# A change to a kernel

A Trainium2 kernel in Tile. Each change is traced through the code before it is run; then its result is given, and at the end why.

## The inputs

From the reference program:

~~~python
D_MODEL = 1024
BATCH = 1
SEQ = 1024
DEPTH = 2
CTX_LEN = 256
GRID_W = 64
HEAD_DIM = 64
N_HEADS = D_MODEL // HEAD_DIM
CONV_CH = D_MODEL // 2
FOURIER_CH = D_MODEL // 2
FOURIER_GROUP = 64
CONV_WIDTH = 3
WIN_ROWS = 8
WIN_COLS = 16
D_FF = 4 * D_MODEL
N_MOD = 6
EPS = 1e-6
kernel_name = "hybrid_conv_fourier_natten_dit_trunk"
_drawn_inputs = setup_inputs
def setup_inputs(seed: int = 0) -> dict:
    key = jax.random.key(seed)
    ks = jax.random.split(key, 20)
    n_even = (DEPTH + 1) // 2
    n_odd = DEPTH // 2
    f32 = jnp.float32
    def nrm(k, shape, s):
        return jax.random.normal(k, shape, f32) * s
    return {
        "x": nrm(ks[0], (BATCH, SEQ, D_MODEL), 1.0),
        "c": nrm(ks[1], (BATCH, D_MODEL), 1.0),
        "ctx": nrm(ks[2], (BATCH, CTX_LEN, D_MODEL), 1.0),
        "c_ctx": nrm(ks[3], (D_MODEL,), 1.0),
        "ada_w": nrm(ks[4], (DEPTH, D_MODEL, N_MOD * D_MODEL), 0.5 * D_MODEL ** -0.5),
        "ada_b": nrm(ks[5], (DEPTH, N_MOD * D_MODEL), 0.02),
        "norm_mix_g": 1.0 + nrm(ks[6], (DEPTH, D_MODEL), 0.02),
        "norm_mlp_g": 1.0 + nrm(ks[7], (DEPTH, D_MODEL), 0.02),
        "mlp_w1": nrm(ks[8], (DEPTH, D_MODEL, D_FF), D_MODEL ** -0.5),
        "mlp_w2": nrm(ks[9], (DEPTH, D_FF, D_MODEL), D_FF ** -0.5),
        "ab_w_in": nrm(ks[10], (n_even, D_MODEL, 3 * CONV_CH + FOURIER_CH), D_MODEL ** -0.5),
        "ab_conv_w": nrm(ks[11], (n_even, CONV_WIDTH, CONV_CH), CONV_WIDTH ** -0.5),
        "ab_w_out": nrm(ks[12], (n_even, CONV_CH + FOURIER_CH, D_MODEL), (CONV_CH + FOURIER_CH) ** -0.5),
        "na_w_qkv": nrm(ks[13], (n_odd, D_MODEL, 3 * N_HEADS * HEAD_DIM), D_MODEL ** -0.5),
        "na_q_g": 1.0 + nrm(ks[14], (n_odd, HEAD_DIM), 0.02),
        "na_k_g": 1.0 + nrm(ks[15], (n_odd, HEAD_DIM), 0.02),
        "na_rpb": nrm(ks[16], (n_odd, N_HEADS, 2 * WIN_ROWS - 1, 2 * WIN_COLS - 1), 0.1),
        "na_w_out": nrm(ks[17], (n_odd, N_HEADS * HEAD_DIM, D_MODEL), (N_HEADS * HEAD_DIM) ** -0.5),
    }
def setup_inputs(seed=0):
    import zlib
    import numpy as np
    out = dict(_drawn_inputs(seed))
    spreads = {}
    factors = {'ctx': 25.504,
     'norm_mix_g': 5.741,
     'norm_mlp_g': 36.92,
     'na_q_g': 200.0,
     'na_k_g': 200.0,
     'na_rpb': 200.0,
     'c_ctx': 8.0,
     'na_w_qkv': 8.0,
     'na_w_out': 8.0}
    for name, (base, spread) in spreads.items():
        noise = np.random.default_rng([zlib.crc32(name.encode()), seed]).standard_normal(out[name].shape)
        drawn = base * np.exp(spread * noise) if base else spread * noise
        out[name] = __import__('jax').numpy.asarray(drawn.astype(out[name].dtype))
    for name, factor in factors.items():
        out[name] = (out[name] * factor).astype(out[name].dtype)
    return out
~~~

## The kernel

This version passes the check below. Parts that the changes do not touch are left out, as marked.

~~~python
from contextlib import ExitStack
import concourse.bass as bass
import concourse.tile as tile
from concourse import mybir
from concourse.masks import make_identity
from concourse._compat import with_exitstack
F32 = mybir.dt.float32
F32R = mybir.dt.float32r
BF16 = mybir.dt.bfloat16
AF = mybir.ActivationFunctionType
ALU = mybir.AluOpType
AX = mybir.AxisListType
PSUM = bass.MemoryType.PSUM
DRAM = bass.MemoryType.DRAM
P = 128
D = 1024
DT = 8
NLAT = 1024
NCTX = 256
NTOK = NLAT + NCTX
EPS = 1e-6
CHUNKS = [(0, 512, 0), (512, 512, 0), (1024, 256, 1)]
BIG = -1.0e38
def rev(ap2d, hi, lo):
    if lo == 0:
        return ap2d[:, hi::-1]
    return ap2d[:, hi:lo - 1:-1]
@with_exitstack
def trunk(ctx: ExitStack, tc, x_t, cx_t, vecs, cc, ada, ada_t, w_in, w_out_2, w_out_4, mlp_w1, mlp_w2, w_qkv, na_w_out_2, na_w_out_4, bias_pad,
          dft_lat, dft_ctx, dft_ch, att_mask, out):
    nc = tc.nc
    PE, ACT, DVE, POOL, SP = nc.tensor, nc.scalar, nc.vector, nc.gpsimd, nc.sync
    pp = ctx.enter_context(tc.tile_pool(name="pp", bufs=1))
    wp = ctx.enter_context(tc.tile_pool(name="wp", bufs=4))
    psp = ctx.enter_context(tc.tile_pool(name="psp", bufs=8, space=PSUM))
    dr = ctx.enter_context(tc.tile_pool(name="dr", bufs=1, space=DRAM))
    def bank():
        return psp.tile([P, 512], F32, tag="ps", name="ps")
    waiting = []
    fillers = []
    def after(n, fn):
        waiting.append([n, fn])
    def tick(fill=0):
        for w in waiting:
            w[0] -= 1
        while waiting and min(w[0] for w in waiting) <= 0:
            k = min(range(len(waiting)), key=lambda a: waiting[a][0])
            waiting.pop(k)[1]()
        for _ in range(fill):
            if fillers:
                fillers.pop(0)()
    def flush():
        while waiting or fillers:
            tick(1)
    ident = pp.tile([P, P], F32, name="ident")
    make_identity(nc, ident)
    ones = pp.tile([P, P], F32, name="ones")
    POOL.memset(ones, 1.0)
    def transpose(dst, src, rows=P):
        PE.transpose(dst, src, ident[:rows, :rows])
    vec = pp.tile([P, 160], F32, name="vec")
    SP.dma_start(vec, vecs)
    def ada_bias(l):
        return vec[:, 48 * l:48 * l + 48]
    def gain(which, l):
        return vec[:, 96 + 16 * which + 8 * l:96 + 16 * which + 8 * l + 8]
    def conv_tap(w, j):
        return vec[:, 144 + 4 * w + j:144 + 4 * w + j + 1]
    mods = [pp.tile([P, 48, 2], F32, name=f"mods{l}") for l in range(2)]
    gtile = [[pp.tile([P, DT, 2], F32, name=f"g{l}{k}") for k in range(2)] for l in range(2)]
    ctx5 = ExitStack()
    bp = ctx5.enter_context(tc.tile_pool(name="bigp", bufs=1))
    x_all = [(pp if i < 2 else bp).tile([P, DT, w], F32, name=f"xT{i}") for i, (_, w, _) in enumerate(CHUNKS)]
    xT = [[x_all[i][:, d, :] for i in range(3)] for d in range(DT)]
    slot, ntmp = [NTOK], [4]
    def big(name, dt=F32R):
        return bp.tile([P, slot[0]], dt, tag="big", name=name, bufs=24)
    def tmp(dt=F32):
        return bp.tile([P, 512], dt, tag="tmp", name="tmp", bufs=ntmp[0])
    def keep():
        return bp.tile([P, 512], F32, tag="ny", name="ny", bufs=3)
    cond, th = tmp()[:, 0:16], tmp()[:, 0:16]
    ACT.activation(th, vec[:, 128:144], AF.Tanh, scale=0.5)
    DVE.scalar_tensor_tensor(out=cond, in0=th, scalar=1.0, in1=vec[:, 128:144], op0=ALU.add, op1=ALU.mult)
    ACT.activation(th[:, 0:1], ones[:, 0:1], AF.Abs_reciprocal_sqrt)
    condT = bp.tile([P, DT, 32], F32, tag="ny", name="condT", bufs=3)
    POOL.memset(condT, 0.0)
    for s in range(2):
        DVE.tensor_scalar(out=condT[:, :, s], in0=cond[:, 8 * s:8 * s + 8], scalar1=0.5, scalar2=None, op0=ALU.mult)
    cond_d = dr.tile([2, D], F32, name="cond_d")
    row, rth = tmp()[0:16, 0:P], tmp()[0:16, 0:P]
    SP.dma_start(row, cc)
    ACT.activation(rth, row, AF.Tanh, scale=0.5)
    DVE.scalar_tensor_tensor(out=rth, in0=rth, scalar=1.0, in1=row, op0=ALU.add, op1=ALU.mult)
    DVE.tensor_scalar(out=rth, in0=rth, scalar1=0.5, scalar2=None, op0=ALU.mult)
    SP.dma_start(cond_d.rearrange("s (k p) -> (s k) p", p=P), rth)
    qk_gain = pp.tile([P, 2], F32, name="qk_gain")
    DVE.tensor_scalar(out=qk_gain[:, 0:1], in0=vec[:, 156:157], scalar1=0.125, scalar2=None, op0=ALU.mult)
    DVE.tensor_copy(qk_gain[:, 1:2], vec[:, 157:158])
    ada_next, ada_raw = [], []
    def ada_issue():
        l, m, kq, dh = ada_next.pop(0)
        raw = wp.tile([P, D], F32, tag="wraw", name="raw", bufs=3)
        SP.dma_start(raw, ada_t[l, m, kq, dh])
        ada_raw.append((l, m, kq, dh, raw))
    def ada_half(m, hf):
        raws = []
        for q in range(4):
            raw = big("araw", F32)[:, 0:D]
            SP.dma_start(raw.rearrange("p (k n) -> p k n", k=2),
                         ada[m, 2 * q:2 * q + 2, :, 512 * hf:512 * hf + 512].rearrange("k p n -> p k n"))
            raws.append(raw)
        def products():
            pa = bank()
            for kt in range(DT):
                for j in range(4):
                    o = 512 * (kt % 2) + j * P
                    PE.matmul(pa[32 * j:32 * j + 32, 0:P], lhsT=condT[:, kt, :], rhs=raws[kt // 2][:, o:o + P],
                              start=(kt == 0), stop=(kt == DT - 1), skip_group_check=True)
            sb = tmp()
            ACT.copy(sb[:, 0:P], pa[:, 0:P])
            pt = bank()
            transpose(pt[:, 0:P], sb[:, 0:P])
            o = 8 * m + 4 * hf
            DVE.tensor_tensor(
                out=mods[0][:, o:o + 4, :], in0=pt[:, 0:P].rearrange("p (j s) -> p j s", s=32)[:, :, 0:2],
                in1=ada_bias(0)[:, o:o + 4].unsqueeze(2).broadcast_to([P, 4, 2]), op=ALU.add)
            if m == 1:
                make_gain(0, 0, 4 * hf, 4 * hf + 4)
        return products
    def make_gain(l, k, d0=0, d1=DT):
        DVE.scalar_tensor_tensor(
            out=gtile[l][k][:, d0:d1, :], in0=mods[l][:, 24 * k + 8 + d0:24 * k + 8 + d1, :], scalar=1.0,
            in1=gain(k, l)[:, d0:d1].unsqueeze(2).broadcast_to([P, d1 - d0, 2]), op0=ALU.add, op1=ALU.mult)
    cond_b = bp.tile([P, 2, 256], F32, name="cond_b")
    junk = bp.tile([P, 256], BF16, name="junk")
    parts = bp.tile([P, 4, DT, 2], F32, name="parts")
    in_cond = []
    def ada_cond(kq):
        if in_cond != [kq]:
            in_cond[:] = [kq]
            SP.dma_start(cond_b, cond_d[:, kq * 256:kq * 256 + 256].unsqueeze(0).broadcast_to([P, 2, 256]))
    def ada_step():
        l, m, kq, dh, raw = ada_raw.pop(0)
        for d in range(4):
            for s in range(2):
                DVE.tensor_tensor_reduce(out=junk, in0=raw[:, d * 256:d * 256 + 256], in1=cond_b[:, s, :], op0=ALU.mult,
                                         op1=ALU.add, scale=1.0, scalar=0.0, accum_out=parts[:, kq, 4 * dh + d, s:s + 1])
        if ada_raw:
            ada_cond(ada_raw[0][2])
        if (kq, dh) == ada_last(m):
            mm = mods[l][:, 8 * m:8 * m + 8, :]
            DVE.tensor_tensor(out=parts[:, 0:2], in0=parts[:, 0:2], in1=parts[:, 2:4], op=ALU.add)
            DVE.tensor_tensor(out=mm, in0=parts[:, 0], in1=parts[:, 1], op=ALU.add)
            DVE.tensor_tensor(out=mm, in0=mm, in1=ada_bias(l)[:, 8 * m:8 * m + 8].unsqueeze(2).broadcast_to([P, DT, 2]), op=ALU.add)
            if m % 3 == 1:
                make_gain(l, m // 3)
    def ada_order(m):
        return [(kq, dh) for kq in (range(4) if m % 2 == 0 else range(3, -1, -1)) for dh in range(2)]
    def ada_last(m):
        return ada_order(m)[-1]
    def ada_filler():
        if ada_raw:
            ada_step()
        if ada_next:
            ada_issue()
            if len(ada_raw) == 1:
                ada_cond(ada_raw[0][2])
    def split_act(dst_hi, dst_lo, src, lo_eng):
        ACT.copy(dst_hi, src)
        lo_eng.tensor_tensor(out=dst_lo, in0=src, in1=dst_hi.bitcast(F32), op=ALU.subtract)
    def pieces(src, n):
        raw = wp.tile([P, D], F32, tag="wraw", bufs=3, name="raw")
        SP.dma_start(raw[:, 0:512 * n], src)
        ws = []
        for i in range(n):
            w = wp.tile([P, 1024], F32R, tag="wsp", name="wsp")
            split_act(w[:, 0:512], w[:, 512:1024], raw[:, 512 * i:512 * i + 512], POOL)
            ws.append(w)
        return ws
    plan = []
    ready = []
    def plan_dense(w, ms):
        plan.append([(w[m], 2) for m in ms])
    def plan_partial(w):
        for m in range(w.shape[0]):
            plan.append([(w[m], 1)])
    def ahead(live):
        while plan and live + sum(len(u) for u in ready) + sum(n for _, n in plan[0]) <= 4:
            ready.append([w for a in plan.pop(0) for w in pieces(*a)])
    def take():
        if not ready:
            ready.append([w for a in plan.pop(0) for w in pieces(*a)])
        u = ready.pop(0)
        ahead(len(u))
        return u
    def mm3(ps, whi, wlo, ahi, alo, first, last):
        PE.matmul(ps, lhsT=whi, rhs=ahi, start=first, stop=False)
        PE.matmul(ps, lhsT=whi, rhs=alo, start=False, stop=False)
        PE.matmul(ps, lhsT=wlo, rhs=ahi, start=False, stop=last)
    def dense(pcs, ci, ahi, alo, ks=(0, DT), ps=None):
        off, w, _ = CHUNKS[ci]
        if ps is None:
            ps = bank()
        for kt in range(*ks):
            pc = pcs[kt // 4]
            q = kt % 4
            mm3(ps[:, :w], pc[:, q * P:q * P + P], pc[:, 512 + q * P:512 + q * P + P],
                ahi[kt][:, off:off + w], alo[kt][:, off:off + w], kt == 0, kt == DT - 1)
        return ps
    def residual(ps, dt, ci, l, k):
        s = CHUNKS[ci][2]
        DVE.scalar_tensor_tensor(out=xT[dt][ci], in0=ps, scalar=mods[l][:, 24 * k + 16 + dt, s:s + 1],
                                 in1=xT[dt][ci], op0=ALU.mult, op1=ALU.add)
    def partial_groups(ahi, alo, l, k, cis, kt, done=None, lag=0):
        nm = 512 // (kt * P)
# ... lines 217 to 219 left out
        def run(m, ci, lo_k, hi_k):
            off, w, _ = CHUNKS[ci]
            if m % nm == 0 and ("m", m // nm) not in state:
                state["m", m // nm] = take()[0]
            pc = state["m", m // nm]
            if (m, ci) not in state:
                state[m, ci] = bank()
            ps = state[m, ci]
            for q in range(lo_k, hi_k):
                o = q * n + (m % nm) * P
                mm3(ps[:, :w], pc[:, o:o + P], pc[:, 512 + o:512 + o + P],
                    ahi[q][:, off:off + w], alo[q][:, off:off + w], q == 0, q == kt - 1)
            if hi_k == kt:
                residual(ps[:, :w], m, ci, l, k)
                if done:
                    done(m, ci)
        order = [(m, ci) for m in range(DT) for ci in cis]
        for i, (m, ci) in enumerate(order):
            if i < lag:
                out_.append(lambda m=m, ci=ci: run(m, ci, 0, kt - 1))
# ... lines 240 to 245 left out
    def rsqrt_newton(v, y, t):
        ACT.activation(y, v, AF.Abs_reciprocal_sqrt)
        DVE.scalar_tensor_tensor(out=t, in0=y, scalar=-0.5, in1=y, op0=ALU.mult, op1=ALU.mult)
        DVE.tensor_tensor(out=t, in0=t, in1=v, op=ALU.mult)
        DVE.scalar_tensor_tensor(out=y, in0=t, scalar=1.5, in1=y, op0=ALU.add, op1=ALU.mult)
    class Norm:
        def __init__(self, l, k, hi, lo, room=None):
            self.l, self.k, self.hi, self.lo = l, k, hi, lo
            self.acc, self.y = {}, {}
            self.room = room or (lambda ci, which: keep())
        def square(self, dt, ci):
            w = CHUNKS[ci][1]
            if dt == 0:
                self.acc[ci] = self.room(ci, 0)
                ACT.activation(self.acc[ci][:, :w], xT[dt][ci], AF.Square)
                return
            sq = tmp()
            ACT.activation(sq[:, :w], xT[dt][ci], AF.Square)
            DVE.tensor_tensor(out=self.acc[ci][:, :w], in0=self.acc[ci][:, :w], in1=sq[:, :w], op=ALU.add)
        def stat(self, ci, ps=None):
            w = CHUNKS[ci][1]
            if ps is None:
                ps = bank()
                PE.matmul(ps[:, :w], lhsT=ones, rhs=self.acc[ci][:, :w], start=True, stop=True)
            v, y, t = tmp(), self.room(ci, 1), tmp()
            DVE.tensor_scalar(out=v[:, :w], in0=ps[:, :w], scalar1=1.0 / D, scalar2=EPS, op0=ALU.mult, op1=ALU.add)
            rsqrt_newton(v[:, :w], y[:, :w], t[:, :w])
            self.y[ci] = y
        def out(self, dt, ci):
            off, w, s = CHUNKS[ci]
            g = gtile[self.l][self.k][:, dt, s:s + 1]
            sh = mods[self.l][:, 24 * self.k + dt, s:s + 1]
            y = self.y[ci]
            a = tmp()
            hs = self.hi[dt][:, off:off + w]
            ls = self.lo[dt][:, off:off + w]
            if dt % 2 == 0:
                DVE.scalar_tensor_tensor(out=a[:, :w], in0=xT[dt][ci], scalar=g, in1=y[:, :w], op0=ALU.mult, op1=ALU.mult)
                ACT.activation(hs, a[:, :w], AF.Identity, bias=sh)
                DVE.scalar_tensor_tensor(out=ls, in0=a[:, :w], scalar=sh, in1=hs.bitcast(F32), op0=ALU.add, op1=ALU.subtract)
            else:
                POOL.tensor_tensor(out=a[:, :w], in0=xT[dt][ci], in1=y[:, :w], op=ALU.mult)
                ACT.activation(a[:, :w], a[:, :w], AF.Identity, bias=sh, scale=g)
                ACT.copy(hs, a[:, :w])
                DVE.tensor_tensor(out=ls, in0=a[:, :w], in1=hs.bitcast(F32), op=ALU.subtract)
        def all_out(self, ci):
            for dt in range(DT):
                self.out(dt, ci)
        def start(self, ci):
            self.stat(ci)
            self.all_out(ci)
    plan_dense(w_in, [0, 4])
    plan_dense(w_in, [8])
    for j in range(1, 4):
        for g in range(3):
            plan_dense(w_in, [4 * g + j])
        if j == 2:
            plan_partial(w_out_2[0])
    for t in range(4):
        plan_dense(w_in, [12 + t])
    plan_partial(w_out_2[1])
    plan_partial(w_out_4)
    plan_partial(w_out_4)
    def plan_mlp(l):
        for fc in range(8):
            if fc == 0:
                plan_dense(mlp_w1[l], [0, 1])
                plan_dense(mlp_w1[l], [2])
                plan_dense(mlp_w1[l], [3])
            else:
                for f in range(4):
                    plan_dense(mlp_w1[l], [4 * fc + f])
            plan_partial(mlp_w2[l, fc])
            if fc == 7:
                plan_partial(mlp_w2[l, fc])
    plan_mlp(0)
    def load_x(ci):
        off, w, s = CHUNKS[ci]
        src = (x_t[:, off:off + w] if s == 0 else cx_t).rearrange("(a p) t -> p a t", p=P)
        for q in range(0, DT, 4):
            SP.dma_start(x_all[ci][:, q:q + 4, :], src[:, q:q + 4, :])
    def sums(ci):
        off, w, _ = CHUNKS[ci]
        acc = sq0[:, off:off + w]
        for dt in range(DT):
            if dt == 0:
                ACT.activation(acc, xT[dt][ci], AF.Square)
                continue
            sq = big("sq", F32)[:, 0:w]
            ACT.activation(sq, xT[dt][ci], AF.Square)
            DVE.tensor_tensor(out=acc, in0=acc, in1=sq, op=ALU.add)
        ps = bank()
        PE.matmul(ps[:, :w], lhsT=ones, rhs=acc, start=True, stop=True)
        return ps
    h_hi = [big(f"hh{d}") for d in range(DT)]
    h_lo = [big(f"hl{d}") for d in range(DT)]
    sq0 = big("sq0", F32)
    y0 = big("y", F32)
    norm = Norm(0, 0, h_hi, h_lo, lambda ci, which: y0[:, CHUNKS[ci][0]:CHUNKS[ci][0] + CHUNKS[ci][1]])
    first = [ada_half(m, 0) for m in (1, 0)]
    for ci in range(2):
        load_x(ci)
    ahead(0)
    load_x(2)
    first[0]()
    first[1]()
    first += [ada_half(m, 1) for m in (1, 0)]
    ada_next.extend((0, m) + o for m in range(2, 6) for o in ada_order(m))
    fillers.extend([ada_filler] * 33)
    y_hi, y_lo = [], []
    axs = {}
    def evac_x(j, ci, ps):
        off, w, _ = CHUNKS[ci]
        if ci == 0:
            axs[j] = big("ax", F32)
        ACT.copy(axs[j][:, off:off + w], ps[:, :w])
    def evac_c(j, ci, ps):
        off, w, _ = CHUNKS[ci]
        ax = axs[j]
        DVE.tensor_tensor(out=ax[:, off:off + w], in0=ps[:, :w], in1=ax[:, off:off + w], op=ALU.mult)
    def conv(j):
        ax, cv = axs[j], big("cv", F32)
        for o, n in ((0, NLAT), (NLAT, NCTX)):
            POOL.tensor_scalar(out=cv[:, o:o + n], in0=ax[:, o:o + n], scalar1=conv_tap(1, j), scalar2=0.0, op0=ALU.mult, op1=ALU.add)
            DVE.scalar_tensor_tensor(out=cv[:, o + 1:o + n], in0=ax[:, o:o + n - 1], scalar=conv_tap(0, j),
                                     in1=cv[:, o + 1:o + n], op0=ALU.mult, op1=ALU.add)
            DVE.scalar_tensor_tensor(out=cv[:, o:o + n - 1], in0=ax[:, o + 1:o + n], scalar=conv_tap(2, j),
                                     in1=cv[:, o:o + n - 1], op0=ALU.mult, op1=ALU.add)
        return cv
    def evac_b(j, ci, ps, cv, yh, yl):
        off, w, _ = CHUNKS[ci]
        cs_ = cv[:, off:off + w]
        DVE.tensor_tensor(out=cs_, in0=ps[:, :w], in1=cs_, op=ALU.mult)
        split_act(yh[:, off:off + w], yl[:, off:off + w], cs_, POOL)
    for j in range(4):
        if j == 0:
            pcs = take()
            open_ = {}
            for hf in range(2):
                if hf:
                    first[2]()
                    first[3]()
                for ci in range(3):
                    if hf == 0:
                        norm.stat(ci, sums(ci))
                    for dt in range(4 * hf, 4 * hf + 4):
                        norm.out(dt, ci)
                    for g, ev in ((0, evac_x), (1, evac_c)):
                        ps = dense(pcs[2 * g:2 * g + 2], ci, h_hi, h_lo, (4 * hf, 4 * hf + 4), open_.get((ci, g)))
                        open_[ci, g] = ps
                        if hf:
                            ev(0, ci, ps)
        else:
            for ev in (evac_x, evac_c):
                pcs = take()
                for ci in range(3):
                    ps = dense(pcs, ci, h_hi, h_lo)
                    ev(j, ci, ps)
                    tick(ci < 2)
        pcs = take()
        cv = conv(j)
        yh, yl = big("yh"), big("yl")
        for ci in range(3):
            ps = dense(pcs, ci, h_hi, h_lo)
            evac_b(j, ci, ps, cv, yh, yl)
            tick(ci < 2)
        y_hi.append(yh)
        y_lo.append(yl)
        if j == 2:
            for g in partial_groups(y_hi[0:2], y_lo[0:2], 0, 0, (0, 1, 2), 2):
                g()
                tick()
    fT = []
    for t in range(4):
        pcs = take()
        f = big("fT", F32)
        for ci, (off, w, s) in enumerate(CHUNKS):
            ps = dense(pcs, ci, h_hi, h_lo)
            ACT.copy(f[:, off:off + w], ps[:, :w])
            tick(ci < 2)
        fT.append(f)
    flush()
    fc_ = keep()
    alt = fc_[:, 296:298]
    POOL.memset(alt[:, 0:1], 1.0 / 32)
    POOL.memset(alt[:, 1:2], -1.0 / 32)
    alt_c = fc_[:, 298:300]
    POOL.memset(alt_c[:, 0:1], 1.0 / 16)
    POOL.memset(alt_c[:, 1:2], -1.0 / 16)
    chm = fc_[:, 0:256]
    SP.dma_start(chm, dft_ch)
    ex = fc_[:, 256:272].rearrange("p (a b) -> p a b", b=4)
    pr2 = fc_[:, 272:280].rearrange("p (a b) -> p a b", b=2)
    fold, cs = [], []
    def fold_tile(t):
        f = fT[t]
        fo = big("fold", F32)
        for base, n, eo, oo in ((0, 1024, 0, 512), (1024, 256, 1024, 1152)):
            hn = n // 2
            fwd = f[:, base + 1:base + hn]
            bwd = rev(f, base + n - 1, base + hn + 1)
            DVE.tensor_tensor(out=fo[:, eo + 1:eo + hn], in0=fwd, in1=bwd, op=ALU.add)
            DVE.tensor_tensor(out=fo[:, oo + 1:oo + hn], in0=fwd, in1=bwd, op=ALU.subtract)
            ACT.copy(fo[:, eo:eo + 1], f[:, base:base + 1])
            POOL.memset(fo[:, oo:oo + 1], 0.0)
        DVE.tensor_reduce(out=pr2[:, t, :], in_=f[:, 0:1024].rearrange("p (n two) -> p two n", two=2), axis=AX.X, op=ALU.add)
        ACT.copy(ex[:, t, 0:1], f[:, 512:513])
        ACT.copy(ex[:, t, 2:3], f[:, 1152:1153])
        DVE.tensor_tensor(out=ex[:, t, 1:2], in0=pr2[:, t, 0:1], in1=pr2[:, t, 1:2], op=ALU.subtract)
        ACT.copy(ex[:, t, 3:4], f[:, 512:513])
        fold.append(fo)
    def tables(n):
        raw = wp.tile([P, D], F32, tag="wraw", bufs=3, name="raw")
        SP.dma_start(raw, dft_lat[n])
        for i in range(2):
            t = big("cs")
            split_act(t[:, 0:512], t[:, 512:1024], raw[:, 512 * i:512 * i + 512], POOL if i else DVE)
            cs.append(t)
    def table_ctx():
        raw = wp.tile([P, D], F32, tag="wraw", bufs=3, name="raw")
        SP.dma_start(raw[:, 0:512], dft_ctx)
        for i in range(2):
            split_act(cs[2 * i][:, 1024:1280], cs[2 * i + 1][:, 1024:1280], raw[:, 256 * i:256 * i + 256], DVE)
    groups = partial_groups(y_hi[2:4], y_lo[2:4], 0, 0, (0, 1, 2), 2)
    for i, g in enumerate(groups):
        g()
        if i % 3 == 0 and i < 12:
# ... lines 473 to 478 left out
    ps = bank()
    for t in range(4):
        PE.matmul(ps[:, 4 * t:4 * t + 4], lhsT=chm[:, 0:P], rhs=ex[:, t, :], start=True, stop=True, skip_group_check=True)
    ACT.copy(gx.rearrange("p a b -> p (a b)"), ps[:, 0:16])
    g_t = [[big("gc") for _ in range(4)], [big("gs") for _ in range(4)]]
    for n in (4, 0, 1, 2, 3):
        for part in range(2):
            ps = bank()
            base = (512 * part + n * P) if n < 4 else (1024 + 128 * part)
            for t in range(4):
                PE.matmul(ps[:, t * P:(t + 1) * P], lhsT=fold[t][:, base:base + P], rhs=chm[:, part * P:part * P + P],
                          start=True, stop=True, skip_group_check=True)
            if n < 4:
                g = g_t[part][n]
                ACT.copy(g[:, 0:512], ps)
                DVE.tensor_tensor(out=g[:, 512:1024], in0=ps, in1=g[:, 0:512].bitcast(F32), op=ALU.subtract)
            else:
                for half in range(2):
                    hi = g_t[part][half][:, 1024:1280]
                    lo = g_t[part][2 + half][:, 1024:1280]
                    src = ps[:, half * 256:half * 256 + 256]
                    ACT.copy(hi, src)
                    DVE.tensor_tensor(out=lo, in0=src, in1=hi.bitcast(F32), op=ALU.subtract)
    f_hi, f_lo = [], []
    for mt in range(4):
        fy = [tmp() for _ in range(3)]
        psc = bank()
        for part in range(2):
            o = 1024 + (mt % 2) * P
            mm3(psc[:, 0:256], g_t[part][mt // 2][:, o:o + P], g_t[part][2 + mt // 2][:, o:o + P],
                cs[2 * part][:, 1024:1280], cs[2 * part + 1][:, 1024:1280], part == 0, part == 1)
        pab = []
        for part in range(2):
            ps = bank()
            for n in range(4):
                g = g_t[part][n]
                cc = cs[4 * part + n]
                mm3(ps, g[:, mt * P:mt * P + P], g[:, 512 + mt * P:512 + mt * P + P],
                    cc[:, 0:512], cc[:, 512:1024], n == 0, n == 3)
# ... lines 518 to 520 left out
        DVE.scalar_tensor_tensor(out=two(fy[2][:, 0:256]), in0=alt_c.unsqueeze(1).broadcast_to([P, 128, 2]), scalar=gx[:, mt, 2:3],
                                 in1=two(psc[:, 0:256]), op0=ALU.mult, op1=ALU.add)
        DVE.scalar_tensor_tensor(out=two(a), in0=alt.unsqueeze(1).broadcast_to([P, 256, 2]), scalar=gx[:, mt, 0:1],
                                 in1=two(pab[0]), op0=ALU.mult, op1=ALU.add)
        DVE.tensor_tensor(out=fy[0], in0=a, in1=pab[1], op=ALU.subtract)
        DVE.tensor_tensor(out=rev(fy[1], 511, 1), in0=a[:, 1:512], in1=pab[1][:, 1:512], op=ALU.add)
        ACT.mul(fy[1][:, 0:1], gx[:, mt, 1:2], 1.0 / 32)
        fh, fl = big("fh"), big("fl")
        for ci, (off, w, _) in enumerate(CHUNKS):
            split_act(fh[:, off:off + w], fl[:, off:off + w], fy[ci][:, :w], DVE if ci == 1 else POOL)
        f_hi.append(fh)
        f_lo.append(fl)
    m_hi = [big(f"mh{d}") for d in range(DT)]
    m_lo = [big(f"ml{d}") for d in range(DT)]
    norm = Norm(0, 1, m_hi, m_lo)
    def close_stream(ga, gb, first, norm, wait=0):
        for g in ga:
            g()
        todo = []
        for ci in first:
            todo.append(lambda ci=ci: norm.stat(ci))
            todo.extend(lambda ci=ci, dt=dt: norm.out(dt, ci) for dt in range(DT))
        per = -(-len(todo) // max(1, len(gb) - 1 - wait))
        for i, g in enumerate(gb):
            g()
            if i >= wait:
# ... lines 547 to 549 left out
        for t in todo:
            t()
    close_stream(partial_groups(f_hi, f_lo, 0, 0, (0, 2), 4, done=norm.square, lag=3),
                 partial_groups(f_hi, f_lo, 0, 0, (1,), 4, done=norm.square), (0, 2), norm)
    def mlp(l, norm, cis, late, fill, end):
        hh, hl = norm.hi, norm.lo
        nf = 8
        def up(pcs, ci, uh, ul, between=None):
            off, w, _ = CHUNKS[ci]
            ps = dense(pcs, ci, hh, hl)
            if between:
                between()
            r, q = tmp(), tmp()
            ACT.activation(r[:, :w], ps[:, :w], AF.Relu)
            hs = uh[:, off:off + w]
            ACT.activation(hs, r[:, :w], AF.Square)
            POOL.tensor_tensor(out=q[:, :w], in0=r[:, :w], in1=r[:, :w], op=ALU.mult)
            DVE.tensor_tensor(out=ul[:, off:off + w], in0=q[:, :w], in1=hs.bitcast(F32), op=ALU.subtract)
        order = [ci for ci in cis if ci != late] + [late]
        for fc in range(nf):
            uh = [big("uh") for _ in range(4)]
            ul = [big("ul") for _ in range(4)]
            f = 0
            if fc == 0:
                pcs = take()
                for n, ci in enumerate(order):
                    for i in range(2):
                        w = pcs[2 * i:2 * i + 2]
                        if (n, i) == (0, 1 - l):
                            up(w, ci, uh[i], ul[i], lambda: norm.stat(late))
                            norm.all_out(late)
                        else:
                            up(w, ci, uh[i], ul[i])
                f = 2
            while f < 4:
                pcs = take()
                for ci in order:
                    up(pcs, ci, uh[f], ul[f])
                    tick(fill and ci < 2)
                f += 1
# ... lines 590 to 599 left out
    def end0(uh, ul):
        a_hi.extend(big(f"ah{d}") for d in range(DT))
        a_lo.extend(big(f"al{d}") for d in range(DT))
        close_stream(partial_groups(uh, ul, 0, 1, (0, 2), 4, done=norm1.square),
                     partial_groups(uh, ul, 0, 1, (1,), 4, done=norm1.square), (0,), norm1, wait=0)
    ada_next.extend((1, m) + o for m in range(6) for o in ada_order(m))
    fillers.extend([ada_filler] * 49)
    mlp(0, norm, (0, 2, 1), 1, 1, end0)
    q_d = dr.tile([8, 2, P, NLAT], F32R, name="q_d")
    k_d = dr.tile([8, 2, P, NTOK], F32R, name="k_d")
    v_d = dr.tile([NTOK, D], F32, name="v_d")
    def load_qkv(u, kind, kts):
        ws = []
        for kt in kts:
            if kt % 2 == 0:
                raw2 = wp.tile([P, D], F32, tag="wraw", bufs=3, name="raw")
                SP.dma_start(raw2.rearrange("p (a b) -> p a b", a=2), w_qkv[kind, u, kt:kt + 2].rearrange("a p n -> p a n"))
            raw = raw2[:, 512 * (kt % 2):512 * (kt % 2) + 512]
            wt = wp.tile([P, 1024], F32R, tag="wsp", name="wsp") if kt < 4 else big("wq")
            split_act(wt[:, 0:512], wt[:, 512:1024], raw, POOL if kt % 2 else DVE)
            ws.append(wt)
        return ws
    def raw_tile(n, dt=F32):
        return wp.tile([P, D], dt, tag="wraw", bufs=3, name="raw")[:, 0:n]
    def load_bias(tb, h):
        base = bias_pad[h:h + 1, 0:1]
        SP.dma_start(tb.rearrange("p a b -> p (a b)"), bass.AP(tensor=base.tensor, offset=base.offset, ap=[[31, 16], [1, 8], [1, 16 * 31]]))
    def bias(bm, tb, mask, o):
        n, b0 = {0: (3, 0), 384: (2, 8), 640: (2, 0)}[o]
        sl = slice(o, o + n * P)
        four = lambda v: v[:, sl].rearrange("p (c a w) -> p c a w", a=16, w=8)
        POOL.tensor_tensor(out=four(bm), in0=tb[:, :, b0:b0 + 8 * n].rearrange("p a (c w) -> p c a w", w=8),
                           in1=four(mask), op=ALU.add)
    def query_blocks(qs, qn_):
        ACT.copy(qs.rearrange("p (c i j) -> p i c j", c=8, i=16)[:, ::-1, :, ::-1],
                 qn_.rearrange("p (i c j) -> p i c j", i=16, c=8))
    def first_head():
        qn_, bm, tb = raw_tile(NLAT), raw_tile(896), raw_tile(16 * 31).rearrange("p (a b) -> p a b", b=31)
        SP.dma_start(qn_, q_d[0, :, 0:64, :].bitcast(F32))
        SP.dma_start(bm, att_mask)
        load_bias(tb, 0)
        for o in (384, 0, 640):
            bias(bm, tb, bm, o)
        qs = raw_tile(NLAT, F32R)
        query_blocks(qs, qn_)
        return qs, bm
    outs = lambda ci, d0, d1: [lambda d=d: norm1.out(d, ci) for d in range(d0, d1)]
    later = {0: [lambda: norm1.stat(2)], 1: outs(2, 0, 4) + [lambda: norm1.stat(1)], 2: outs(2, 4, 8), 3: outs(1, 0, 3), 4: outs(1, 3, 6), 5: outs(1, 6, 8)}
    units = [(u, kind) for u in range(2) for kind in (1, 0, 2)]
    ws = load_qkv(*units[0], range(8))
    for n, (u, kind) in enumerate(units):
        tiles = [0, 1, 2, 3] + ([] if kind == 0 else [8, 9]) + [4, 5, 6, 7]
        nxt = []
        for i, tt in enumerate(tiles):
            ps = bank()
            for kt in range(DT):
                ah = a_hi[kt][:, tt * P:(tt + 1) * P]
                al = a_lo[kt][:, tt * P:(tt + 1) * P]
                wh, wl = ws[kt][:, 0:512], ws[kt][:, 512:1024]
                PE.matmul(ps, lhsT=ah, rhs=wh, start=(kt == 0), stop=False)
                PE.matmul(ps, lhsT=ah, rhs=wl, start=False, stop=False)
                PE.matmul(ps, lhsT=al, rhs=wh, start=False, stop=(kt == DT - 1))
            if n == 0:
                for f in later.get(i, ()):
                    f()
            tick()
            if n + 1 == len(units) and i == 0:
                head0 = first_head()
            if n + 1 == len(units) and i == 3:
                ACT.activation(bp.tile([P, 24], F32, tag="sm", name="sm", bufs=2)[:, 0:1], ones[:, 0:1], AF.Exp)
            if n + 1 < len(units):
                if i == len(tiles) - 4:
                    nxt = load_qkv(*units[n + 1], range(4, 8))
                if i == len(tiles) - 1:
                    nxt = load_qkv(*units[n + 1], range(0, 4)) + nxt
            if kind == 2:
                vt = tmp()
                ACT.copy(vt, ps)
                (ACT if n + 1 == len(units) else SP).dma_start(v_d[tt * P:(tt + 1) * P, u * 512:u * 512 + 512], vt)
                continue
            sq = tmp()
            ACT.activation(sq, ps, AF.Square)
            sm = bp.tile([P, 24], F32, tag="sm", name="sm", bufs=2)
            ss, yy, ee = sm[:, 0:8], sm[:, 8:16], sm[:, 16:24]
            DVE.tensor_reduce(out=ss, in_=sq.rearrange("p (h d) -> p h d", d=64), axis=AX.X, op=ALU.add)
            DVE.tensor_scalar(out=ss, in0=ss, scalar1=1.0 / 64, scalar2=EPS, op0=ALU.mult, op1=ALU.add)
            rsqrt_newton(ss, yy, ee)
            qn = keep()
            DVE.tensor_tensor(out=qn.rearrange("p (h d) -> p h d", d=64), in0=ps.rearrange("p (h d) -> p h d", d=64),
                              in1=yy.unsqueeze(2).broadcast_to([P, 8, 64]), op=ALU.mult)
            def turn(qn=qn, kind=kind, u=u, tt=tt):
                pt = bank()
                for q in range(4):
                    transpose(pt[:, q * P:(q + 1) * P], qn[:, q * P:(q + 1) * P])
                th_, tl_ = tmp(F32R), tmp(F32R)
                gg = qk_gain[:, kind:kind + 1]
                ACT.activation(th_, pt, AF.Identity, scale=gg)
                DVE.scalar_tensor_tensor(out=tl_, in0=pt, scalar=gg, in1=th_.bitcast(F32), op0=ALU.mult, op1=ALU.subtract)
                dst = q_d if kind == 0 else k_d
                for hl, src in enumerate((th_, tl_)):
                    SP.dma_start(dst[u * 4:u * 4 + 4, hl, :, tt * P:(tt + 1) * P].rearrange("a p t -> p a t").bitcast(F32),
                                 src.rearrange("p (a t) -> p a t", a=4).bitcast(F32))
# ... lines 702 to 710 left out
    op_ = ctx.enter_context(tc.tile_pool(name="op", bufs=4, reuse_waits="tile"))
    ap = ctx7.enter_context(tc.tile_pool(name="atp", bufs=2, reuse_waits="tile"))
    maskt = ap.tile([P, 896], F32, name="maskt", bufs=1)
    def load_v(pr):
        vt = ap.tile([P, 10, P], F32, tag="vt", name="vt")
        win = v_d[0:NLAT, pr * P:(pr + 1) * P].rearrange("(r c w) d -> c r w d", c=8, w=8)
        for c in range(8):
            SP.dma_start(vt[:, c, :], win[c])
        SP.dma_start(vt[:, 8:10, :], v_d[NLAT:NTOK, pr * P:(pr + 1) * P].rearrange("(a p) d -> p a d", p=P))
        return vt
    def load_keys(h):
        pr, e = divmod(h, 2)
        kht = ap.tile([P, NTOK], F32R, tag="kh", name="kh", bufs=2)
        klt = ap.tile([P, NTOK], F32R, tag="kl", name="kl", bufs=2)
        for n, kk in enumerate((kht, klt)):
            SP.dma_start(kk.bitcast(F32), k_d[pr, n:n + 1, e * 64:e * 64 + 64, :].broadcast_to([2, 64, NTOK]).bitcast(F32))
        return kht, klt
    def load_tb(h):
        tb = ap.tile([P, 16, 31], F32, tag="tb", name="tb", bufs=2)
        load_bias(tb, h)
        return tb
    def load_head(h, tb=None):
        pr, e = divmod(h, 2)
        if tb is None:
            tb = load_tb(h)
        qn_ = raw_tile(NLAT)
        SP.dma_start(qn_, q_d[pr, :, e * 64:e * 64 + 64, :].bitcast(F32))
        return qn_, tb, load_keys(h)
    def queries(ld):
        qn_, tb, keys = ld
        qs = ap.tile([P, NLAT], F32R, tag="qs", name="qs", bufs=2)
        bm = ap.tile([P, 896], F32, tag="bm", name="bm", bufs=2)
        query_blocks(qs, qn_)
        return qs, *keys, bm
    def window(t):
        if t == 0:
            return 0, 2, 384
        if t == 7:
            return 6, 2, 640
        return t - 1, 3, 0
    o_hi, o_lo = [], []
    cur = {}
    def scores(h, k):
# ... lines 754 to 756 left out
        for e in range(2):
# ... lines 758 to 760 left out
            sl = bank()
            for n, kk in enumerate((kh, kl)):
                kw = kk[:, 0:NLAT].rearrange("p (r c w) -> p c r w", c=8, w=8)[:, c0:c0 + nb]
                PE.matmul(sl[:, 0:nb * P], lhsT=lq, rhs=kw, start=(n == 0), stop=(n == 1))
            for n, kk in enumerate((kh, kl)):
                PE.matmul(sc[:, e * 256:e * 256 + 256], lhsT=lq, rhs=kk[:, NLAT:NTOK], start=(n == 0), stop=(n == 1), skip_group_check=True)
            sls.append(sl)
        mx = ap.tile([P, 8], F32, tag="mx", name="mx", bufs=4)
        ps_ = []
        sbs = []
        for e in range(2):
            _, nb, bo = window(2 * k + e)
            n = nb * P
            sb = ap.tile([P, 384], F32, tag="sb", name="sb", bufs=3)
            DVE.tensor_tensor_reduce(out=sb[:, 0:n], in0=sls[e][:, 0:n], in1=bm[:, bo:bo + n], op0=ALU.add, op1=ALU.max,
                                     scale=1.0, scalar=-3.0e38, accum_out=mx[:, e:e + 1])
            sbs.append(sb)
        DVE.tensor_reduce(out=mx[:, 2:4], in_=sc.rearrange("p (a b) -> p a b", a=2), axis=AX.X, op=ALU.max)
        DVE.scalar_tensor_tensor(out=mx[:, 4:6], in0=mx[:, 0:2], scalar=0.0, in1=mx[:, 2:4], op0=ALU.add, op1=ALU.max)
        DVE.tensor_scalar(out=mx[:, 6:8], in0=mx[:, 4:6], scalar1=-1.0, scalar2=None, op0=ALU.mult)
        sums = ap.tile([P, 6], F32, tag="sums", name="sums", bufs=3)
        for e in range(2):
            n = window(2 * k + e)[1] * P
            p = ap.tile([P, 640], F32, tag="p", name="p", bufs=6)
            ACT.activation(p[:, 0:n], sbs[e][:, 0:n], AF.Exp, bias=mx[:, 6 + e:7 + e], accum_out=sums[:, e:e + 1])
            ACT.activation(p[:, n:n + 256], sc[:, e * 256:e * 256 + 256], AF.Exp, bias=mx[:, 6 + e:7 + e], accum_out=sums[:, 2 + e:3 + e])
            ps_.append(p)
        cur["p", h, k] = ps_, sums
    def scale_p(h, k):
        ps_, sums = cur["p", h, k]
        DVE.tensor_tensor(out=sums[:, 4:6], in0=sums[:, 0:2], in1=sums[:, 2:4], op=ALU.add)
        DVE.reciprocal(sums[:, 4:6], sums[:, 4:6])
        for e, eng in ((0, DVE), (1, POOL)):
            n = window(2 * k + e)[1] * P + 256
            eng.tensor_scalar(out=ps_[e][:, 0:n], in0=ps_[e][:, 0:n], scalar1=sums[:, 4 + e:5 + e], scalar2=0.0, op0=ALU.mult, op1=ALU.add)
    def turn_p(h, k):
        pts, _ = cur.pop(("p", h, k))
        pT = [ap.tile([P, 640], F32, tag="pT", name="pT", bufs=4) for _ in range(2)]
# ... lines 799 to 810 left out
    def values(h, k):
# ... lines 812 to 827 left out
        if e == 0:
            cur["o"] = [op_.tile([P, NLAT], F32R, tag=t, name=t) for t in ("oh", "ol")]
        oh, ol = cur["o"]
        rows = slice(64 * e, 64 * e + 64)
        ou = ap.tile([P, NLAT], F32, tag="ou", name="ou", bufs=2)
# ... lines 833 to 878 left out
    bp = ctx6.enter_context(tc.tile_pool(name="bigp2", bufs=1, reuse_waits="tile"))
# ... lines 880 to 882 left out
    norm = Norm(1, 1, m_hi, m_lo)
    close_stream(partial_groups(o_hi[6:], o_lo[6:], 1, 0, (0,), 2, done=norm.square, lag=3),
                 partial_groups(o_hi[4:], o_lo[4:], 1, 0, (1,), 4, done=norm.square), (0,), norm, wait=2)
    def end1(uh, ul):
        def store(m, ci):
            off, w, _ = CHUNKS[ci]
            SP.dma_start(out[m * P:(m + 1) * P, off:off + w], xT[m][ci])
        for ci in range(2):
            for g in partial_groups(uh, ul, 1, 1, (ci,), 4, done=store):
                g()
    mlp(1, norm, (0, 1), 1, 0, end1)
    ctx6.close()
_INS = ["x", "c", "ctx", "c_ctx", "ada_w", "ada_b", "norm_mix_g", "norm_mlp_g", "mlp_w1", "mlp_w2",
# ... lines 896 to 922 left out
def laid_out(inp):
# ... lines 924 to 927 left out
    parts = [cols(inp["ada_b"]), cols(inp["norm_mix_g"]), cols(inp["norm_mlp_g"]), cols(inp["c"]), cols(inp["c_ctx"]),
             cols(inp["ab_conv_w"]), np.tile(inp["na_q_g"].reshape(-1, 1), (2, 1)), np.tile(inp["na_k_g"].reshape(-1, 1), (2, 1))]
    parts = np.concatenate(parts, 1)
    vecs[:, :parts.shape[1]] = parts
    def tall(w):
        return c(w.reshape(8, P, -1, P).transpose(2, 1, 0, 3).reshape(-1, P, 8 * P))
    def flat(w, kt):
        n = 512 // kt
        return c(w.reshape(kt, P, D // n, n).transpose(2, 1, 0, 3).reshape(-1, P, 512))
# ... lines 937 to 958 left out
def kernel(**inputs):
# ... lines 960 to 966 left out
    for name, a in laid_out({n: _np.asarray(inputs[n]) for n in _INS}).items():
        arrays[f"in_{name}_dram"] = a
        args.append(nc.dram_tensor(f"in_{name}_dram", a.shape, _mybir.dt.from_np(a.dtype), kind="ExternalInput").ap())
    out = nc.dram_tensor("out_0_dram", (D, NLAT), _mybir.dt.float32, kind="ExternalOutput").ap()
# ... lines 971 to 975 left out
~~~

## The check

Each version is built for the chip and then run in the instruction-level simulator with its race detector on. The run must end, and the outputs must be finite and agree with the reference within bounds. A version can fail by a data race, a semaphore race, a deadlock, NaN or inf, wrong values, a read of memory that it has not written, or a refusal by the build. The simulator fills memory that was never written with NaN and refuses most reads of bytes that still belong to an earlier tile. Tile gives a tile its slot at its first write; tiles of one tag take their slots in the order in which the code first writes them, while other ready work may be reordered; a deadlock over slots is found when the kernel is built.

## Change 1, to the kernel above

~~~diff
--- before.py
+++ after.py
@@ -82,7 +82,6 @@
     cond, th = tmp()[:, 0:16], tmp()[:, 0:16]
     ACT.activation(th, vec[:, 128:144], AF.Tanh, scale=0.5)
     DVE.scalar_tensor_tensor(out=cond, in0=th, scalar=1.0, in1=vec[:, 128:144], op0=ALU.add, op1=ALU.mult)
-    ACT.activation(th[:, 0:1], ones[:, 0:1], AF.Abs_reciprocal_sqrt)
     condT = bp.tile([P, DT, 32], F32, tag="ny", name="condT", bufs=3)
     POOL.memset(condT, 0.0)
     for s in range(2):
@@ -91,6 +90,7 @@
     row, rth = tmp()[0:16, 0:P], tmp()[0:16, 0:P]
     SP.dma_start(row, cc)
     ACT.activation(rth, row, AF.Tanh, scale=0.5)
+    ACT.activation(th[:, 0:1], ones[:, 0:1], AF.Abs_reciprocal_sqrt)
     DVE.scalar_tensor_tensor(out=rth, in0=rth, scalar=1.0, in1=row, op0=ALU.add, op1=ALU.mult)
     DVE.tensor_scalar(out=rth, in0=rth, scalar1=0.5, scalar2=None, op0=ALU.mult)
     SP.dma_start(cond_d.rearrange("s (k p) -> (s k) p", p=P), rth)
@@ -294,7 +294,6 @@
         def start(self, ci):
             self.stat(ci)
             self.all_out(ci)
-    plan_dense(w_in, [0, 4])
     plan_dense(w_in, [8])
     for j in range(1, 4):
         for g in range(3):
@@ -324,29 +323,33 @@
         src = (x_t[:, off:off + w] if s == 0 else cx_t).rearrange("(a p) t -> p a t", p=P)
         for q in range(0, DT, 4):
             SP.dma_start(x_all[ci][:, q:q + 4, :], src[:, q:q + 4, :])
-    def sums(ci):
+    def squares(ci, d0, d1, acc, eng):
         off, w, _ = CHUNKS[ci]
-        acc = sq0[:, off:off + w]
-        for dt in range(DT):
-            if dt == 0:
+        acc = acc[:, off:off + w]
+        for dt in range(d0, d1):
+            if dt == d0:
                 ACT.activation(acc, xT[dt][ci], AF.Square)
                 continue
             sq = big("sq", F32)[:, 0:w]
             ACT.activation(sq, xT[dt][ci], AF.Square)
-            DVE.tensor_tensor(out=acc, in0=acc, in1=sq, op=ALU.add)
+            eng.tensor_tensor(out=acc, in0=acc, in1=sq, op=ALU.add)
+    def sums(ci, accs):
+        off, w, _ = CHUNKS[ci]
         ps = bank()
-        PE.matmul(ps[:, :w], lhsT=ones, rhs=acc, start=True, stop=True)
+        for i, acc in enumerate(accs):
+            PE.matmul(ps[:, :w], lhsT=ones, rhs=acc[:, off:off + w], start=(i == 0), stop=(i == len(accs) - 1))
         return ps
     h_hi = [big(f"hh{d}") for d in range(DT)]
     h_lo = [big(f"hl{d}") for d in range(DT)]
-    sq0 = big("sq0", F32)
+    sq0, sq1 = big("sq0", F32), big("sq1", F32)
     y0 = big("y", F32)
     norm = Norm(0, 0, h_hi, h_lo, lambda ci, which: y0[:, CHUNKS[ci][0]:CHUNKS[ci][0] + CHUNKS[ci][1]])
     first = [ada_half(m, 0) for m in (1, 0)]
-    for ci in range(2):
-        load_x(ci)
-    ahead(0)
+    load_x(0)
+    w0 = [pieces(w_in[4 * g][:, 0:512], 1)[0] for g in range(2)]
+    load_x(1)
     load_x(2)
+    w0 += [pieces(w_in[4 * g][:, 512:1024], 1)[0] for g in range(2)]
     first[0]()
     first[1]()
     first += [ada_half(m, 1) for m in (1, 0)]
@@ -379,22 +382,41 @@
         split_act(yh[:, off:off + w], yl[:, off:off + w], cs_, POOL)
     for j in range(4):
         if j == 0:
-            pcs = take()
             open_ = {}
-            for hf in range(2):
+            def part(ci, hf, g):
+                open_[ci, g] = dense(w0[g::2], ci, h_hi, h_lo, (4 * hf, 4 * hf + 4), open_.get((ci, g)))
                 if hf:
-                    first[2]()
-                    first[3]()
-                for ci in range(3):
-                    if hf == 0:
-                        norm.stat(ci, sums(ci))
-                    for dt in range(4 * hf, 4 * hf + 4):
-                        norm.out(dt, ci)
-                    for g, ev in ((0, evac_x), (1, evac_c)):
-                        ps = dense(pcs[2 * g:2 * g + 2], ci, h_hi, h_lo, (4 * hf, 4 * hf + 4), open_.get((ci, g)))
-                        open_[ci, g] = ps
-                        if hf:
-                            ev(0, ci, ps)
+                    (evac_x, evac_c)[g](0, ci, open_[ci, g])
+            def outs(ci, hf):
+                for dt in range(4 * hf, 4 * hf + 4):
+                    norm.out(dt, ci)
+            squares(0, 0, 8, sq0, DVE)
+            squares(1, 0, 4, sq0, DVE)
+            norm.stat(0, sums(0, [sq0]))
+            squares(1, 4, 8, sq1, POOL)
+            outs(0, 0)
+            part(0, 0, 0)
+            norm.stat(1, sums(1, [sq0, sq1]))
+            squares(2, 0, 4, sq0, POOL)
+            outs(1, 0)
+            part(0, 0, 1)
+            squares(2, 4, 8, sq1, DVE)
+            part(1, 0, 0)
+            norm.stat(2, sums(2, [sq0, sq1]))
+            outs(2, 0)
+            part(1, 0, 1)
+            outs(0, 1)
+            part(2, 0, 0)
+            part(2, 0, 1)
+            first[2]()
+            first[3]()
+            part(0, 1, 0)
+            outs(1, 1)
+            part(0, 1, 1)
+            outs(2, 1)
+            for ci in (1, 2):
+                for g in range(2):
+                    part(ci, 1, g)
         else:
             for ev in (evac_x, evac_c):
                 pcs = take()
~~~

### Trace

1. The diff in order.
 - Preamble: the `Abs_reciprocal_sqrt` table warm-up, which writes `th[:, 0:1]`, moves below the `rth` Tanh; tag `tmp`.
 - Plan: `plan_dense(w_in, [0, 4])` is removed.
 - `sums` is split into `squares` (accumulates into a given tile, adds on DVE or POOL; tags `big`) and `sums` (one or two `ones` matmuls into one bank).
 - A new `big` tile `sq1` is added.
 - Loads: `ahead(0)` is removed. Four single pieces `w0` are taken by `pieces(..., 1)`; tags `wraw` (3 slots) and `wsp` (4 slots).
 - The j == 0 block is unrolled by hand into `part`, `outs`, `squares`, `stat`, with `first[2]()` and `first[3]()` placed at a new point.

2. Warm-up move. The tiles of tag `tmp` are `cond`, `th`, `row`, `rth`: four, with `ntmp = [4]`. `th` is read by the DVE line for `cond` before the moved ACT write, and nobody reads it afterwards. Four slots hold all four tiles, so the longer life of `th` blocks none of them.

3. Do the `w0` pieces hold the right weights? `tall` yields [16, 128, 1024], eight k-tiles of 128 columns. `w_in[4 * g][:, 0:512]` is k-tiles 0 to 3 of row 0 or 4. The list is [g0 low, g1 low, g0 high, g1 high], so `w0[g::2]` gives [low, high] for that g. `dense` picks `pcs[kt // 4]`: kt 0..3 low, kt 4..7 high. `raw[:, 0:512 * n]` with n = 1 matches the source width of 512. The indices agree.

4. `wsp` slots. `w0` takes all 4. The next `take()` comes after the block, with `ready` empty. It pieces row 8 into slots freed by the last `part` matmuls, and those do not depend on `take`. `ahead(2)` then allows one further unit of 2: 2 + 0 + 2 = 4. For `wraw`, the fourth piece reuses a slot freed by its split on ACT and POOL. No cycle appears.

5. `squares` and `sums`. Chunk 0 puts all eight into `sq0`. Chunk 1 puts 0..3 into `sq0` and 4..7 into `sq1`; chunk 2 does likewise. Each accumulator column range is first written by the ACT Square at `dt == d0`, then added to. `sums(1, [sq0, sq1])` follows both calls for chunk 1, and `sums(2, ...)` follows both for chunk 2. The bank group is start on i = 0, stop on the last. The POOL adds touch only SBUF, which the Trainium skill's PSUM page requires of GpSimd. These values are sound.

6. PSUM banks. The open groups grow to (0,0), (0,1), (1,0) before `norm.stat(2, ...)` needs one: 4 of 8. All six are open when `first[2]()` runs, and `pa` and `pt` make 8. `first[3]()` waits for the banks of `first[2]`, whose readers are ACT and DVE lines that need no further bank.

7. `big` slots: could the new order lock up? After both `ada_half` batches, the second batch holds 8 `araw` tiles until `first[2]` and `first[3]`. During `outs(0, 1)` the live tiles are those 8, `y`, hh/hl 0..3 (8), then hh/hl 4..7 (8): 25 against 24. `sq0` and `sq1` are finished after `sums(2)`. The 25th is `hl7`, written on DVE by `DVE.tensor_tensor(out=ls, ...)` for dt = 7. It waits for an `araw`. The release comes from the `first[2]` matmuls on PE, which read `condT` and `raws`, write the seventh bank, and need nothing from `hl7`. The `hl7` line also does not read `mods`, so the later write of `mods` adds no edge back to it. The wait is met; no deadlock is established.

8. What does `outs(0, 1)` read? `norm.out(dt, 0)` for dt = 4..7 takes `g = gtile[0][0][:, dt, s:s + 1]` and `sh = mods[0][:, dt, s:s + 1]`. Who writes these? `products` in `ada_half(m, hf)` writes `mods[0][:, o:o + 4, :]` with `o = 8 * m + 4 * hf`. `first` is [(1,0), (0,0), (1,1), (0,1)].
 - `first[0]`: o = 8, then `make_gain(0, 0, 0, 4)`.
 - `first[1]`: o = 0, columns 0..3.
 - `first[2]`: o = 12, then `make_gain(0, 0, 4, 8)`.
 - `first[3]`: o = 4, columns 4..7.
 So `gtile[0][0][:, 4:8]` and `mods[0][:, 4:8]` have their only writers in `first[2]` and `first[3]`. The fillers extend only `(0, m)` for m in 2..5 and cannot supply them.

9. Is the order really read before write? The old loop called `first[2]()` and `first[3]()` at the top of hf = 1, ahead of every `norm.out` with dt ≥ 4. The new text has `outs(0, 1)`, `part(2, 0, 0)`, `part(2, 0, 1)`, and only then `first[2]()` and `first[3]()`. Dependencies follow the traced order, so the later writes are held behind the reads. The dt = 4 line `DVE.scalar_tensor_tensor(out=a..., scalar=g, ...)` therefore takes a scalar from bytes of `gtile` with no writer before it. `ACT.activation(hs, ..., bias=sh)` does the same with `mods`. Both tiles are in `pp` with bufs=1, where no earlier tile left data.

10. Other places. `outs(1, 1)` and `outs(2, 1)` come after `first[3]()` and read written columns. `part(0, 1, 0)` consumes the spoilt chunk 0 tiles 4..7. `outs(·, 0)` reads columns 0..3, which `first[0]` and `first[1]` supply.

11. Weighing: the slot wait in step 7 closes. The fault in steps 8 and 9 is certain on every schedule: four k-tiles of chunk 0 are normalised with gains and shifts that nothing has written. Memory in that state holds NaN, so a non-finite value is its consequence, but the first event is the read itself. The forecast is a read of never-written memory at `outs(0, 1)`.

Verdict before the run: it reads memory that it has not written, or goes out of bounds (chance of passing: 3 in 100).

### Result

The version read memory that it had not written, or went out of bounds.

~~~text
RuntimeError: Attempt to read data for sbuf tensor g00_77 (id: 11) accessed memory that's uninitialized
~~~

## Trying a fix

Steps 8 and 9 found this. The message's `g00_77` (id: 11) is `gtile[0][0]`, named `g{l}{k}`, whose columns 4 to 7 `outs(0, 1)` reads too early. A repair must place `first[2]()` and `first[3]()` ahead of that call; hoisting them keeps the new interleaving.

~~~diff
--- before.py
+++ after.py
@@ -406,9 +406,9 @@
             outs(2, 0)
             part(1, 0, 1)
+            first[2]()
+            first[3]()
             outs(0, 1)
             part(2, 0, 0)
             part(2, 0, 1)
-            first[2]()
-            first[3]()
             part(0, 1, 0)
             outs(1, 1)
~~~

Both products now write gains and shifts 4 to 7 before any `norm.out` with dt of 4 or more. Only four accumulation groups are open there, so `pa` and `pt` of both products fit eight banks. The 25th `big` tile, `hl7`, waits for an `araw` whose matmuls already stand earlier and need no such tile. A hidden fault in the split sums or the weight pieces remains possible, but none was found. Chance of passing: 90 in 100.

The patched version passed the check.

The pass confirms that calling both products before `outs(0, 1)` closes the read. It does not show separately that the shifts in `mods[0][:, 4:8]` were at fault, nor does it cover a chip, on which the patched version was not run. This cures the fault and adds no wait beyond the needed order, except that `part(2, 0, 0)` and `part(2, 0, 1)` now follow the products in TensorE's queue. No other printed call needs mending.

## Why change 1 failed

The deciding rule is the check's: memory must be written before it is read. Tile orders accesses as traced, so a write placed below a read waits for it and cannot supply it. A chip would be harmed too (not run): by the code, k-tiles 4 to 7 of chunk 0 would be scaled and shifted by whatever SBUF held.

The trace in hindsight. The forecast before the run was right, and steps 8 and 9 decided it.

Step 4 is loose on one point: the hf = 1 calls of `part` read only the high pieces, so the two low slots, the first that row 8 can take, are freed by `part(2, 0, 0)` and `part(2, 0, 1)` and not by the last `part` calls.

Recounted: 8 `araw`, `y`, 8 and 8 h tiles give 25 against `bufs=24`. In the failing version six open groups plus `pa` and `pt` give 8 banks. In the patched version four groups are open when `first[2]()` runs. `ahead(2)` gives 2 + 0 + 2 = 4.

Step 3 rests partly on left-out lines of `laid_out`: `tall` is printed, its use for `w_in` is not. The run settles step 7's doubt, since the failing version was built and reached the simulator, so no slot deadlock was found. The patched version's pass supports steps 3 to 5 in the simulator; step 6's count of six open groups belongs to the failing order.

To carry over. When an unrolled loop reorders calls that read per-column gains and shifts, list for each column range the one call that writes it and check that this call still stands above the first read in the traced order.
